# A change to a kernel

A Trainium2 kernel in raw Bass. Each change is traced through the code before it is run; then its result is given, and at the end why.

## The inputs

From the reference program:

~~~python
D_MODEL = 1024
BATCH = 1
SEQ = 512
DEPTH = 2
DEC_BATCH = 8
DEC_SEQ = 8
PAST_LEN = 256
PAGE_SIZE = 128
N_HEADS_A = 8
HEAD_DIM_A = 64
WIDTH_A = N_HEADS_A * HEAD_DIM_A
Q_BLOCK = 128
WIDTH_B = 512
N_BLOCKS_B = 8
BLOCK_B = WIDTH_B // N_BLOCKS_B
CONV_B = 4
LRU_C = 8.0
WIDTH_C = 512
CONV_C = 3
N_BRANCH = 3
FFN_HIDDEN = 2816
RMS_EPS = 1e-6
IN_SIZES = (WIDTH_A, WIDTH_A, WIDTH_A, N_HEADS_A, WIDTH_B, WIDTH_B, WIDTH_C, WIDTH_C, WIDTH_C, N_BRANCH * D_MODEL)
N_IN = 3 * WIDTH_A + N_HEADS_A + 2 * WIDTH_B + 3 * WIDTH_C + N_BRANCH * D_MODEL
N_MIX = WIDTH_A + WIDTH_B + WIDTH_C
kernel_name = 'fox_rglru_shortconv_macaron_step'
~~~

The reference program's inputs, by name, type and shape:

~~~text
x_prompt: float32 [1, 512, 1024]
x_sample: float32 [8, 8, 1024]
cache_k: float32 [20, 2, 128, 8, 64]
cache_v: float32 [20, 2, 128, 8, 64]
cache_logf: float32 [20, 2, 128, 8]
state_lru_h: float32 [8, 2, 512]
state_lru_conv: float32 [8, 2, 3, 512]
state_sc_conv: float32 [8, 2, 2, 512]
page_table: int32 [8, 2]
ffn1_norm: float32 [2, 1024]
ffn1_w_in: float32 [2, 1024, 5632]
ffn1_w_out: float32 [2, 2816, 1024]
mix_norm: float32 [2, 1024]
w_in: float32 [2, 1024, 7176]
b_forget: float32 [2, 8]
q_norm: float32 [2, 64]
k_norm: float32 [2, 64]
lru_conv_w: float32 [2, 4, 512]
lru_conv_b: float32 [2, 512]
lru_wa: float32 [2, 8, 64, 64]
lru_ba: float32 [2, 512]
lru_wx: float32 [2, 8, 64, 64]
lru_bx: float32 [2, 512]
lru_lambda: float32 [2, 512]
sc_conv_w: float32 [2, 3, 512]
w_branch: float32 [2, 1536, 1024]
w_out: float32 [2, 1024, 1024]
ffn2_norm: float32 [2, 1024]
ffn2_w_in: float32 [2, 1024, 5632]
ffn2_w_out: float32 [2, 2816, 1024]
~~~

## The kernel

This version passes the check below. Parts that the changes do not touch are left out, as marked.

~~~python
from contextlib import ExitStack
import concourse.bass as bass
import numpy as np
from concourse import mybir
F32 = mybir.dt.float32
F32R = mybir.dt.float32r
BF16 = mybir.dt.bfloat16
I32 = mybir.dt.int32
ALU = mybir.AluOpType
ACT = mybir.ActivationFunctionType
AX = mybir.AxisListType
P = 128
D = 1024
KD = D // P
DEPTH = 2
SEQ = 512
QB = SEQ // P
SB, ST = 8, 8
NS = SB * ST
N = SEQ + NS
HF = N // 2
H, HD = 8, 64
PAIRS = H // 2
# ... lines 24 to 26 left out
PAGE = 128
NPG = 2
PAST = NPG * PAGE
N_IN = 3 * WID + H + 2 * WID + 3 * WID + 3 * D
COL_Q, COL_K, COL_V, COL_F = 0, WID, 2 * WID, 3 * WID
# ... lines 32 to 37 left out
XB, XCW = UB - HB_, UC - HC_
SB0, SC0 = HB_ + SEQ, HC_ + SEQ
R_CW, R_CB, R_BA, R_BX, R_LAM, R_SW, R_H0, R_CS, R_SS, NR = 0, 4, 5, 6, 7, 8, 11, 19, 43, 59
O_HP, O_CP, O_SP, O_HS, O_CS, O_SS, NO = 0, 1, 4, 6, 14, 38, 54
# ... lines 42 to 56 left out
    def slot(self, k):
        return (self.first_tile + k) % 4
    def turn(self, k, layer, step=0):
        whole = self.plan["layer_tiles"] // 4
        return layer * whole + step * (self.tiles // 4) + (self.plan["before"] + self.first_tile + k) // 4
# ... lines 62 to 92 left out
def build(nc, t_in, t_out):
    S, plan = make_plan()
    with ExitStack() as ctx:
        ctx.enter_context(nc.allow_non_contiguous_dma(reason="one value per partition: forget biases"))
        def sem(name):
            return ctx.enter_context(nc.semaphore(name))
        def sb(name, shape, dt=F32, where=ctx):
            return where.enter_context(nc.sbuf_tensor(name, shape, dt))
        ps = [ctx.enter_context(nc.psum_tensor(f"ps{i}", [P, 2, 512], F32)) for i in range(4)]
        x = sb("x", [P, KD, N])
        hh = sb("hh", [P, KD, N], F32R)
        hl = sb("hl", [P, KD, N], F32R)
# ... lines 105 to 108 left out
        identb = sb("identb", [P, P], BF16)
        maskd = sb("maskd", [P, P], BF16)
# ... lines 111 to 125 left out
        small = sb("small", [P, 64])
        tmp = [sb(f"tmp{i}", [P, UB + 1]) for i in range(7)]
        ident = const[:, C_ID:C_ID + P]
# ... lines 129 to 136 left out
            rowsg = sb("rowsg", [26, DEPTH, P], F32, m)
            cmask = sb("cmask", [P, 2 * P], F32, m)
            spt = [sb(f"spt{i}", [P, DEPTH, 4], F32, m) for i in range(5)]
        with ExitStack() as m:
            yout = sb("yout", [P, 5, D], F32, m)
        with ExitStack() as m:
            o = sb("o", [P, 12, N], F32, m)
            with ExitStack() as m2:
# ... lines 145 to 151 stand in the diff
                kp = sb("kp", [P, N], F32, m2)
                cp = sb("cp", [96, SEQ], BF16, m2)
                ck = sb("ck", [96, SEQ], BF16, m2)
                cq = [sb(f"cq{i}", [96, SEQ], BF16, m2) for i in range(2)]
                rhss = sb("rhss", [P, 3 * P], F32, m2)
                lhss = sb("lhss", [P, P], F32, m2)
                qeo = [sb(f"qeo{i}", [P, P], F32, m2) for i in range(2)]
                cs = sb("cs", [P, PAST + ST], F32, m2)
                lfp = sb("lfp", [P, NPG, 2 * NS], F32, m2)
                lf = sb("lf", [F_W, N], F32, m2)
                vp = sb("vp", [P, 5, P], F32, m2)
                vtok = sb("vtok", [P, 5, WID], F32, m2)
                kout = sb("kout", [P, 5, P], F32, m2)
                lfo = sb("lfo", [P, 5, H], F32, m2)
# ... lines 166 to 181 left out
        x_loaded = sem("x_loaded")
        in_loaded, pages_loaded = sem("in_loaded"), sem("pages_loaded")
        unit_loaded = [sem(f"unit_loaded{i}") for i in range(2)]
        hi_ready, lo_ready = sem("hi_ready"), sem("lo_ready")
        filled = [sem(f"filled{i}") for i in range(4)]
        freed = [sem(f"freed{i}") for i in range(4)]
        consts_ready = sem("consts_ready")
        pre_done = sem("pre_done")
        sq_ready, sq_added = sem("sq_ready"), sem("sq_added")
        rstd_ready, hh_ready, h_ready = sem("rstd_ready"), sem("hh_ready"), sem("h_ready")
        by_ready, gelu_ready, gate_ready = sem("by_ready"), sem("gelu_ready"), sem("gate_ready")
        silu_ready, a_ready = sem("silu_ready"), sem("a_ready")
        wf_loaded, wf_hi, wf_ready = sem("wf_loaded"), sem("wf_hi"), sem("wf_ready")
# ... lines 195 to 205 stand in the diff
        m_ready = sem("m_ready")
        y_stored = sem("y_stored")
        def wait_apart(eng, what, value):
            if not isinstance(value, int):
                value = eng.snap(value)
                eng.compute_val(value)
            eng.wait_ge(pre_done, 1)
            eng.wait_ge(what, value)
        def cols(k):
            return ps[k][:, :, 0:HF]
        def chunk(buf, at):
# ... lines 217 to 222 stand in the diff
            if rowwise:
                return wraw[:, u, j * 4 * P:(j + 1) * 4 * P].rearrange("p (k c) -> p k c", c=P)
            return wraw[:, u, :].rearrange("p (k c) -> p k c", c=256)[:, :, j * P:(j + 1) * P]
        def split_tile(buf, j, rowwise=False):
            n = 4 if rowwise else KD
            return buf[:, j, 0:n * P].rearrange("p (k c) -> p k c", c=P)
        def ahead(st, k):
            k2 = k + 2
            rowwise = st is S["pair"] and k2 in (6, 7)
# ... lines 232 to 234 left out
        def _(sp):
# ... lines 236 to 240 left out
            for n, name in enumerate(("q_norm", "k_norm")):
                for e in range(2):
                    sp.dma_start(rowsg[24 + n:25 + n, :, HD * e:HD * (e + 1)], t_in[name].rearrange("(a l) d -> a l d", a=1)).then_inc(in_loaded, 16)
# ... lines 244 to 255 left out
            def load(st, k, L, i, *parts):
# ... lines 257 to 260 left out
                for name, k0, kc, c0, nc_ in parts:
                    src = t_in[name].rearrange("l (k p) n -> l p k n", p=P)[bass.ds(L, 1), :, k0:k0 + kc, bass.ds(c0, nc_)]
# ... lines 263 to 279 left out
            def past_forgets(L):
                norm = S["ffn1norm"]
                wait_apart(sp, filled[norm.slot(0)], norm.turn(0, L) + 1)
                sp.wait_ge(pages_loaded, 16)
                for s in range(SB):
                    for g in range(NPG):
                        page = sp.value_load(pages[0:1, s * NPG + g:s * NPG + g + 1], min_val=0, max_val=t_in["cache_k"].shape[0] - 1)
                        src = t_in["cache_logf"][bass.ds(page, 1), bass.ds(L, 1), :, :].rearrange("a b t h -> (a b t) h")
                        sp.dma_start(lfp[:, g, s * H:(s + 1) * H], src).then_inc(lfp_loaded, 16)
            with sp.Fori(0, DEPTH) as L:
                sp.wait_ge(wf_ready, L + 1)
                for e in range(2):
                    src = t_in["w_in"].rearrange("l (k p) n -> l p k n", p=P)[bass.ds(L, 1), :, :, COL_F:COL_F + H]
                    sp.dma_start(wfr[:, :, H * e:H * (e + 1)], src.rearrange("l p k n -> p (l k) n")).then_inc(wf_loaded, 16)
                ffn("ffn1", L)
                fv = S["fv"]
                for k in range(2):
                    load(fv, k, L, 0, ("w_in", 0, KD, COL_V + 256 * k, 256))
                pr = S["pair"]
                with sp.Fori(0, PAIRS) as p:
                    def pages_of(name):
                        for s in range(SB):
                            for g in range(NPG):
                                page = sp.value_load(pages[0:1, s * NPG + g:s * NPG + g + 1], min_val=0, max_val=t_in["cache_k"].shape[0] - 1)
                                src = t_in[name].rearrange("a l t h d -> a l t (h d)")[bass.ds(page, 1), bass.ds(L, 1), :, bass.ds(p * P, P)]
                                sp.dma_start(kv[:, s * NPG + g, :], src.rearrange("a b t n -> (a b t) n")).then_inc(kv_loaded, 16)
# ... lines 306 to 312 stand in the diff
                            sp.dma_start(wab[HD * e:HD * (e + 1), j, HD * e:HD * (e + 1)], src).then_inc(wab_loaded, 16)
                    pages_of("cache_k")
                    load(pr, 3, L, p, ("w_in", 0, KD, p * P + COL_SB, P))
                    wait_apart(sp, filled[pr.slot(8)], pr.turn(8, L, p) + 1)
                    pages_of("cache_v")
                mg = S["merge"]
                with sp.Fori(0, mg.steps) as i:
# ... lines 320 to 322 left out
                with sp.Fori(0, 2) as i:
                    for k in range(2):
                        load(S["out"], k, L, i, ("w_out", 0, KD, i * 512 + 256 * k, 256))
                ffn("ffn2", L)
            sp.wait_ge(lo_ready, 2 * DEPTH * plan["layer_units"] - 2 + AHEAD)
            src = t_in["w_out"].rearrange("l (k p) n -> l p k n", p=P)[0, :, :, 0:256]
            sp.dma_start(wraw[:, 0, :].rearrange("p (k c) -> p k c", c=256), src).then_inc(unit_loaded[0], 32)
# ... lines 330 to 342 left out
        def _(pe):
            def wait_psum(st, k, L, i=0):
                pe.wait_ge(freed[st.slot(k)], st.turn(k, L, i))
# ... lines 346 to 357 left out
            def plain(st, k, w, chunks, rhs_hi, rhs_lo, L, i=0, before=None):
                wait_weights(st, w, L, i)
                wait_psum(st, k, L, i)
                project(st.slot(k), w, chunks, rhs_hi, rhs_lo, before=before).then_inc(filled[st.slot(k)], 1)
# ... lines 362 to 414 left out
            with pe.Fori(0, DEPTH) as L:
# ... lines 416 to 449 left out
                for g in range(NPG):
                    last = pe.transpose(ps[fv.slot(3)][:, 0, g * P:(g + 1) * P], lfp[:, g, :], ident)
                pe.wait_ge(rstd_ready, L + 1)
                for b in range(5):
                    tok = slice(b * P, b * P + P) if b < 4 else slice(N - P, N)
                    out = ps[fv.slot(3)][:, 1, b * P:(b + 1) * P] if b < 4 else ps[fv.slot(3)][:, 0, 2 * P:3 * P]
                    last = pe.transpose(out, tmp[6][:, tok], ident)
# ... lines 457 to 463 left out
                for b in range(5):
                    tok = slice(b * P, b * P + P) if b < 4 else slice(N - P, N)
                    last = pe.transpose(ps[fv.slot(7)][:, 0, b * H:(b + 1) * H], lf[0:H, tok], ident[0:H, 0:H])
                last.then_inc(filled[fv.slot(7)], 1)
                pr = S["pair"]
                with pe.Fori(0, PAIRS) as p:
                    it = L * PAIRS + p
                    plain(pr, 0, 0, range(KD), hh, hl, L, p)
                    plain(pr, 1, 1, range(KD), hh, hl, L, p)
                    plain(pr, 2, 2, range(KD), hh, hl, L, p)
                    for k in (3, 4):
                        pe.wait_ge(qk_squared, it * 2 + (k - 2))
                        wait_psum(pr, k, L, p)
                        for half in range(2):
                            last = pe.matmul(ps[pr.slot(k)][:, half, 0:HF], bones, tmp[k - 3][:, half * HF:half * HF + HF], start=True, stop=True)
                        last.then_inc(filled[pr.slot(k)], 1)
                    plain(pr, 5, 3, range(KD), hh, hl, L, p)
                    plain(pr, 6, 4, range(KD), hh, hl, L, p)
                    pe.wait_ge(kv_loaded, it * 512 + 256)
                    for k in (7, 8):
                        wait_psum(pr, k, L, p)
                        for g in range(8):
# ... lines 486 to 505 stand in the diff
                    out = ps[pr.slot(13)][:, 0, :]
                    pe.matmul(out[:, 0:3 * P], lhss[:], rhss[:], start=True, stop=False, skip_group_check=True)
                    pe.matmul(out[:, PAST:PAST + P], identb[:], masks[:], start=False, stop=False, skip_group_check=True)
                    for q in qeo:
# ... lines 510 to 522 stand in the diff
                        wait_psum(pr, k, L, p)
                        for half in range(2):
                            last = pe.matmul(ps[pr.slot(k)][:, half, 0:XB // 2], wab[:, k - 15, :],
                                             tmp[3][:, half * (XB // 2):(half + 1) * (XB // 2)], start=True, stop=True)
                        last.then_inc(filled[pr.slot(k)], 1)
                    offs = [0, P, 3 * P, 6 * P]
                    koffs = [0, 4 * P, 7 * P, 9 * P]
                    def transposed(e, k0):
                        pe.wait_ge(prob_ready, it * 3 + (e + 1))
                        for kb in range(QB):
                            k = k0 + kb // 2
                            if kb % 2 == 0:
                                wait_psum(pr, k, L, p)
                            for qb in range(kb, QB):
                                last = pe.transpose(ps[pr.slot(k)][:, kb % 2, (qb - kb) * P:(qb - kb + 1) * P],
# ... lines 538 to 551 stand in the diff
                    for c in range(3):
                        last = pe.transpose(ps[pr.slot(19)][:, 0, c * P:(c + 1) * P], probs[:, c * P:(c + 1) * P], ident)
                    last.then_inc(filled[pr.slot(19)], 1)
                    wait_weights(pr, 6, L, p)
                    wait_psum(pr, 20, L, p)
# ... lines 557 to 576 stand in the diff
                for t in range(4):
                    last = pe.transpose(ps[st.slot(0)][0:NO, 0, t * P:(t + 1) * P], fout[:, t, :], ident)
                last.then_inc(filled[st.slot(0)], 1)
                mg = S["merge"]
                with pe.Fori(0, mg.steps) as i:
                    for b in range(3):
                        for j in range(2):
                            plain(mg, 4 * b + j, 4 * b + j, range(KD), hh, hl, L, i)
                        pe.wait_ge(o_ready, L * 12 + 4 * (b + 1))
                        for j in range(2, 4):
                            plain(mg, 4 * b + j, 4 * b + j, range(4 * b, 4 * b + 4), oh, ol, L, i)
                with pe.Fori(0, 2) as i:
                    for k in range(4):
                        plain(S["out"], k, k, range(KD), mh, ml, L, i, before=(lambda c: pe.wait_ge(m_ready, L * 8 + (c + 1))) if k == 0 else None)
                ffn("ffn2", 2, L)
                for g in range(plan["tiles_used"], plan["layer_tiles"]):
                    pe.wait_ge(freed[g % 4], L * (plan["layer_tiles"] // 4) + (PRE_TILES + g) // 4)
                    pe.transpose(ps[g % 4][:, 0, 0:P], ident, ident).then_inc(filled[g % 4], 1)
            post = DEPTH * plan["layer_tiles"] + PRE_TILES
            last_st = S["ffn2"][-1][1]
            for k in range(4):
                pe.wait_ge(freed[last_st.slot(k)], last_st.turn(k, DEPTH - 1, 1) + 1)
            for b in range(5):
# ... lines 600 to 602 left out
                for c in range(KD):
                    last = pe.transpose(ps[g % 4][:, c // 4, (c % 4) * P:(c % 4 + 1) * P], x[:, c, tok], ident)
                last.then_inc(filled[g % 4], 1)
        @block.scalar
        def _(act):
            def wait_tile(st, k, L, i=0):
                act.wait_ge(filled[st.slot(k)], st.turn(k, L, i) + 1)
            def split_ahead(st, w, k, L, i=0, into=whi):
                if k is not None:
                    wait_tile(st, k, L, i)
                u, j, rowwise = ahead(st, w)
                base = st.first_unit + u
                slot = base % 2
                act.wait_ge(unit_loaded[slot], L * (plan["layer_units"] // 2 * 32) + i * (st.units // 2 * 32) + (base // 2 + 1) * 32)
                act.activation(split_tile(into, j, rowwise), raw_tile(slot, j, rowwise), ACT.Copy).then_inc(hi_ready, 1)
# ... lines 618 to 676 left out
            with act.Fori(0, DEPTH) as L:
# ... lines 678 to 693 left out
                for u in range(2):
                    k = (1, 4)[u]
                    wait_tile(fv, k, L)
                    for b in range(5):
                        if b == 4:
                            wait_tile(fv, k + 1, L)
                        ins = act.activation(vtok[:, b, u * 256:(u + 1) * 256],
# ... lines 701 to 708 left out
                with act.Fori(0, PAIRS) as p:
                    it = L * PAIRS + p
                    def free(k):
                        return freed[pr.slot(k)]
                    for k in (0, 1):
                        split_ahead(pr, k, k, L, p)
                        act.wait_ge(free(k), pr.turn(k, L, p) + 1)
                        act.activation(tmp[k][:, 0:N], (qp, kp)[k][:], ACT.Square).then_inc(qk_squared, 1)
                    split_ahead(pr, 2, 2, L, p)
                    for k in (3, 4):
                        wait_tile(pr, k, L, p)
                        act.activation(two(tmp[k - 3][:, 0:N]), cols(pr.slot(k)), ACT.Sqrt, bias=eps[:, 0:1]).then_inc(free(k), 1)
                    split_ahead(pr, 3, 5, L, p)
                    act.activation(two(chunk(o, p + 4)), cols(pr.slot(5)), ACT.Copy).then_inc(free(5), 1)
                    split_ahead(pr, 4, 6, L, p)
                    act.activation(two(tmp[5][:, 0:N]), cols(pr.slot(6)), ACT.Copy).then_inc(free(6), 1)
                    for k in (7, 8):
                        wait_tile(pr, k, L, p)
                        act.activation(kpt[:, (k - 7) * 1024:(k - 6) * 1024], ps[pr.slot(k)][:, :, :].rearrange("p b n -> p (b n)"), ACT.Copy)\
# ... lines 728 to 769 stand in the diff
                    act.activation(chunk(o, p + 4), chunk(o, p + 4), ACT.Gelu_apprx_tanh).then_inc(gelu_ready, 1)
                    act.wait_ge(root_in, it + 1)
# ... lines 772 to 788 stand in the diff
                wait_tile(st, 0, L)
                act.wait_ge(f_ready, L + 1)
                for c in range(12):
                    act.activation(oh[:, c, :], o[:, c, :], ACT.Copy).then_inc(oh_ready, 1)
                act.activation(frow[:, :], ps[st.slot(0)][0:NO, 0, :], ACT.Copy).then_inc(freed[st.slot(0)], 1)
                mg = S["merge"]
                with act.Fori(0, mg.steps) as i:
                    for b in range(3):
                        for j in range(4):
                            k = 4 * b + j
                            split_ahead(mg, k, k, L, i)
                            if j < 2:
                                act.wait_ge(freed[mg.slot(k)], mg.turn(k, L, i) + 1)
# ... lines 802 to 807 left out
                for g in range(plan["tiles_used"], plan["layer_tiles"]):
                    act.wait_ge(filled[g % 4], L * (plan["layer_tiles"] // 4) + (PRE_TILES + g) // 4 + 1)
                    act.activation(small[:, 60:61], ps[g % 4][:, 0, 0:1], ACT.Copy).then_inc(freed[g % 4], 1)
# ... lines 811 to 817 left out
        def _(dve):
            def wait_tile(st, k, L, i=0):
                dve.wait_ge(filled[st.slot(k)], st.turn(k, L, i) + 1)
            def split_ahead(st, w, L, i=0, hi=whi, lo=wlo):
                u, j, rowwise = ahead(st, w)
                slot = (st.first_unit + u) % 2
                dve.wait_ge(hi_ready, st.unit(0, L, i) * 2 + (w + 3))
                dve.tensor_tensor(split_tile(lo, j, rowwise), raw_tile(slot, j, rowwise), split_tile(hi, j, rowwise).bitcast(F32),
                                  ALU.subtract).then_inc(lo_ready, 1)
# ... lines 827 to 925 left out
            with dve.Fori(0, DEPTH) as L:
# ... lines 927 to 992 left out
                with dve.Fori(0, PAIRS) as p:
                    it = L * PAIRS + p
                    def free(k):
                        return freed[pr.slot(k)]
# ... lines 997 to 1012 left out
                    bx, norm = ps[pr.slot(2)], tmp[6]
# ... lines 1014 to 1027 left out
                    for par in range(2):
                        for e in range(2):
                            hs = slice(HD * e, HD * (e + 1))
                            dst = qeo[par][hs, :].rearrange("p (a b h q) -> p a b h q", b=2, h=2, q=ST)[:, :, par, e, :]
                            src = qp[hs, SEQ:N].rearrange("p (a b q) -> p a b q", b=2, q=ST)[:, :, par, :]
                            ins = dve.tensor_copy(dst, src)
                    ins.then_inc(qk_ready, 1)
                    def taps(out, u, n, w0, kw, bias):
                        if bias is None:
                            dve.tensor_scalar(out[:, 0:n], u[:, 0:n], prow[:, w0:w0 + 1], None, ALU.mult)
                        else:
                            dve.tensor_scalar(out[:, 0:n], u[:, 0:n], prow[:, w0:w0 + 1], prow[:, bias:bias + 1], ALU.mult, ALU.add)
                        for j in range(1, kw):
                            dve.drain()
                            ins = dve.scalar_tensor_tensor(out=out[:, 0:n], in0=u[:, j:j + n], scalar=prow[:, w0 + j:w0 + j + 1],
                                                           in1=out[:, 0:n], op0=ALU.mult, op1=ALU.add)
                        return ins
                    split_ahead(pr, 3, L, p)
# ... lines 1046 to 1098 stand in the diff
                        .then_inc(root_in, 1)
                    dve.tensor_tensor(I_[:, 0:XB], I_[:, 0:XB], XC_[:, 0:XB], ALU.mult)
                    wait_tile(pr, 20, L, p)
                    sbp = ps[pr.slot(20)]
                    oc = o[:, bass.ds(p + 8, 1), :].rearrange("p a n -> p (a n)")
                    dve.tensor_tensor(oc[:, 0:HF], uc[:, 0:HF], sbp[:, 0, 0:HF], ALU.mult)
                    dve.tensor_tensor(oc[:, HF:SEQ], uc[:, HF:SEQ], sbp[:, 1, 0:SEQ - HF], ALU.mult)
                    ocs = o[:, bass.ds(p + 8, 1), SEQ:N].rearrange("p a (s t) -> p (a s) t", t=ST)
                    dve.tensor_tensor(ocs, sequences(uc, SC0, STEP_C, 0, ST), sbp[:, 1, SEQ - HF:HF].rearrange("p (s t) -> p s t", t=ST), ALU.mult).then_inc(free(20), 1)
                    split_ahead(pr, 6, L, p)
                    split_ahead(pr, 7, L, p)
                    dve.drain()
                    dve.wait_ge(root_ready, it + 1)
                    dve.tensor_tensor(I_[:, 0:XB], I_[:, 0:XB], T_[:, 0:XB], ALU.mult)
                    dve.tensor_tensor(small[:, 48:56], one_each(A, 0), prow[:, R_H0:R_H0 + SB], ALU.mult)
                    dve.drain()
                    dve.tensor_tensor(one_each(I_, 0), one_each(I_, 0), small[:, 48:56], ALU.add)
# ... lines 1116 to 1119 left out
                    dve.wait_ge(gelu_ready, it + 1)
# ... lines 1121 to 1168 left out
        def _(pool):
# ... lines 1170 to 1179 left out
            with pool.Fori(0, DEPTH) as L:
                add_squares(L * 24 + 8)
                fv, pr, st = S["fv"], S["pair"], S["state"]
                for k in (1, 2, 4, 5):
                    wait_apart(pool, freed[fv.slot(k)], fv.turn(k, L) + 1)
                dst = t_out["prompt_v"].rearrange("a l (b p) h d -> l p (a b) (h d)", p=P)[bass.ds(L, 1)]
                pool.dma_start(dst.rearrange("l p b n -> p (l b) n"), vtok[:, 0:4, :]).then_inc(v_stored, 16)
                dst = t_out["sample_v"].rearrange("s l t h d -> l s t (h d)")[bass.ds(L, 1)].rearrange("l s t n -> (l s) t n")
                pool.dma_start(dst, vtok[NS:P, 4, :]).then_inc(v_stored, 16)
                wait_apart(pool, freed[fv.slot(7)], fv.turn(7, L) + 1)
                dst = t_out["prompt_logf"].rearrange("a l (b p) h -> l p (a b) h", p=P)[bass.ds(L, 1)]
                pool.dma_start(dst.rearrange("l p b n -> p (l b) n"), lfo[:, 0:4, :]).then_inc(lf_stored, 16)
                dst = t_out["sample_logf"].rearrange("s l t h -> l s t h")[bass.ds(L, 1)].rearrange("l s t n -> (l s) t n")
                pool.dma_start(dst, lfo[NS:P, 4, :]).then_inc(lf_stored, 16)
# ... lines 1194 to 1200 stand in the diff
                    pool.dma_start(dst.rearrange("l s t n -> (l s) t n"), kout[NS:P, 4, :])\
                        .then_inc(k_stored, 16)
                wait_apart(pool, freed[st.slot(0)], st.turn(0, L) + 1)
                for name, r, n in (("prompt_lru_h", O_HP, 1), ("prompt_lru_conv", O_CP, HB_), ("prompt_sc_conv", O_SP, HC_),
                                   ("sample_lru_h", O_HS, SB), ("sample_lru_conv", O_CS, HB_), ("sample_sc_conv", O_SS, HC_)):
                    out = t_out[name]
                    if len(out.shape) == 3:
                        dst = out[:, bass.ds(L, 1), :].rearrange("s l n -> (s l) n")
                        pool.dma_start(dst, frow[r:r + n, :]).then_inc(f_stored, 16)
                    elif name.startswith("prompt"):
                        dst = out[:, bass.ds(L, 1), :, :].rearrange("s l r n -> (s l r) n")
                        pool.dma_start(dst, frow[r:r + n, :]).then_inc(f_stored, 16)
                    else:
                        dst = out[:, bass.ds(L, 1), :, :].rearrange("s l r n -> (s l) r n")
                        pool.dma_start(dst, frow[r:r + n * SB, :]).then_inc(f_stored, 16)
# ... lines 1216 to 1248 left out
def kernel(**inputs):
# ... lines 1250 to 1256 left out
    t_in = {name[3:]: nc.dram_tensor(name, a.shape, _mybir.dt.from_np(a.dtype), kind="ExternalInput").ap()
            for name, a in arrays.items()}
    t_out = {name: nc.dram_tensor(f"out_{name}", shape, _mybir.dt.float32, kind="ExternalOutput").ap()
# ... lines 1260 to 1263 left out
~~~

## The check

Each version is built for the chip and then run in the instruction-level simulator with its race detector on. The run must end, and the outputs must be finite and agree with the reference within bounds. A version can fail by a data race, a semaphore race, a deadlock, NaN or inf, wrong values, a read of memory that it has not written, or a refusal by the build. The simulator fills memory that was never written with NaN and refuses most reads of bytes that still belong to an earlier tile.

## Change 1, to the kernel above

~~~diff
--- before.py
+++ after.py
@@ -145,7 +145,7 @@
                 kv = sb("kv", [P, SB * NPG, P], F32, m2)
                 kpt = sb("kpt", [P, SB * PAST], F32, m2)
                 prob = [sb(f"prob{i}", [P, 10 * P], F32, m2) for i in range(2)]
-                probt = sb("probt", [P, 10 * P], F32, m2)
+                probt = [sb("probt", [P, 10 * P], F32, m2), kpt[:, 6 * P:16 * P]]
                 probs = sb("probs", [P, 3 * P], F32, m2)
                 probst = sb("probst", [P, 3 * P], F32, m2)
                 qp = sb("qp", [P, N], F32, m2)
@@ -195,11 +195,12 @@
         lfp_loaded, lfp_ready = sem("lfp_loaded"), sem("lfp_ready")
         absz_ready, expz_ready, logf_ready = sem("absz_ready"), sem("expz_ready"), sem("logf_ready")
         v_stored, k_stored, lf_stored, f_stored = sem("v_stored"), sem("k_stored"), sem("lf_stored"), sem("f_stored")
+        sample_pv, sample_rows = sem("sample_pv"), sem("sample_rows")
         kv_loaded, wab_loaded = sem("kv_loaded"), sem("wab_loaded")
         qk_squared, qk_ready = sem("qk_squared"), sem("qk_ready")
         xc_ready = sem("xc_ready")
         max_ready, exp_ready, prob_ready = sem("max_ready"), sem("exp_ready"), sem("prob_ready")
-        pv_done, vp_ready = sem("pv_done"), sem("vp_ready")
+        logits_ready, vp_ready = sem("logits_ready"), sem("vp_ready")
         gates_ready, root_in, root_ready = sem("gates_ready"), sem("root_in"), sem("root_ready")
         f_ready = sem("f_ready")
         oh_ready, o_ready = sem("oh_ready"), sem("o_ready")
@@ -217,6 +218,13 @@
             return buf[:, bass.ds(at, 1), :].rearrange("p a n -> p (a n)")
         def norm_gain(L, at):
             return gains[:, bass.ds(L, 1), bass.ds(at, 1)].rearrange("p l n -> p (l n)")
+        LOGIT_ORDER = ((0, 2, 3, 1), (1, 0, 2, 3))
+        def logits(e, qb):
+            pr = S["pair"]
+            if qb == 1:
+                return ps[pr.slot(10)][:, e, 0:2 * P]
+            own = ps[pr.slot((9, 11)[e])]
+            return own[:, 1, :] if qb == 3 else own[:, 0, 0:P] if qb == 0 else own[:, 0, P:4 * P]
         def two(ap):
             return ap.rearrange("p (b n) -> p b n", b=2)
         def raw_tile(u, j, rowwise=False):
@@ -306,7 +314,7 @@
                     load(pr, 0, L, p, ("w_in", 0, KD, p * P + COL_Q, P), ("w_in", 0, KD, p * P + COL_K, P))
                     load(pr, 1, L, p, ("w_in", 0, KD, p * P + COL_BX, P), ("w_in", 0, KD, p * P + COL_BY, P))
                     load(pr, 2, L, p, ("w_in", 0, KD, p * P + COL_SC, P), ("w_in", 0, KD, p * P + COL_SX, P))
-                    wait_apart(sp, filled[pr.slot(21)], pr.turn(21, L, p) - 5)
+                    wait_apart(sp, filled[pr.slot(23)], pr.turn(23, L, p) - 5)
                     for j, name in enumerate(("lru_wa", "lru_wx")):
                         for e in range(2):
                             src = t_in[name][bass.ds(L, 1), bass.ds(p * 2 + e, 1), :, :].rearrange("a b i j -> (a b i) j")
@@ -486,20 +494,25 @@
                             last = pe.transpose(ps[pr.slot(k)][:, g // 4, (g % 4) * P:(g % 4 + 1) * P], kv[:, (k - 7) * 8 + g, :], ident)
                         last.then_inc(filled[pr.slot(k)], 1)
                     pe.wait_ge(qk_ready, it + 1)
-                    for e in range(2):
-                        for qb in range(QB):
-                            k = 9 + 2 * e + qb // 2
-                            if qb % 2 == 0:
-                                wait_psum(pr, k, L, p)
-                            n = (qb + 1) * P
-                            out = ps[pr.slot(k)][:, qb % 2, :]
+                    for k in (9, 10, 11):
+                        wait_psum(pr, k, L, p)
+                    for qb in range(QB):
+                        n = (qb + 1) * P
+                        qs = slice(qb * P, (qb + 1) * P)
+                        for e in range(2):
                             hs = slice(HD * e, HD * (e + 1))
-                            qs = slice(qb * P, (qb + 1) * P)
-                            pe.matmul(out[:, 0:n], qp[hs, qs], kp[hs, 0:n], start=True, stop=False)
-                            pe.matmul(out[:, 0:n], cq[e][:, qs], ck[:, 0:n], start=False, stop=False)
-                            last = pe.matmul(out[:, qb * P:n], identb[:], maskd[:], start=False, stop=True)
-                            if qb % 2:
-                                last.then_inc(filled[pr.slot(k)], 1)
+                            pe.matmul(logits(e, qb), qp[hs, qs], kp[hs, 0:n], start=True, stop=False, skip_group_check=True)
+                        for e in range(2):
+                            pe.matmul(logits(e, qb), cq[e][:, qs], ck[:, 0:n], start=False, stop=False, skip_group_check=True)
+                        for e in range(2):
+                            last = pe.matmul(logits(e, qb)[:, qb * P:n], identb[:], maskd[:], start=False, stop=True, skip_group_check=True)
+                            if qb == 3:
+                                last.then_inc(filled[pr.slot((9, 11)[e])], 1)
+                        if qb == 1:
+                            last.then_inc(filled[pr.slot(10)], 1)
+                        elif qb < 3:
+                            last.then_inc(logits_ready, 1)
+                    plain(pr, 12, 5, range(KD), hh, hl, L, p)
                     wait_psum(pr, 13, L, p)
                     for k in (7, 8):
                         pe.wait_ge(freed[pr.slot(k)], pr.turn(k, L, p) + 1)
@@ -510,13 +523,14 @@
                         pe.matmul(out[:, PAST:PAST + P], q[:], kp[:, N - P:N], start=False, stop=False, skip_group_check=True)
                     for s in range(SB):
                         quad = slice(32 * (s // 2), 32 * (s // 2) + 32)
-                        pe.matmul(out[quad, 0:PAST], qeo[s % 2][:, quad], kpt[:, s * PAST:(s + 1) * PAST],
-                                  start=False, stop=(s == SB - 1), skip_group_check=True, tile_position=(0, quad.start))
-                    pe.transpose(ps[pr.slot(13)][:, 0, 3 * P:4 * P], kp[:, N - P:N], ident)
+                        last = pe.matmul(out[quad, 0:PAST], qeo[s % 2][:, quad], kpt[:, s * PAST:(s + 1) * PAST],
+                                         start=False, stop=(s == SB - 1), skip_group_check=True, tile_position=(0, quad.start))
+                    last.then_inc(filled[pr.slot(13)], 1)
+                    wait_psum(pr, 14, L, p)
+                    pe.transpose(ps[pr.slot(14)][:, 0, 0:P], kp[:, N - P:N], ident)
                     for b in range(4):
-                        last = pe.transpose(ps[pr.slot(13)][:, 1, b * P:(b + 1) * P], kp[:, b * P:(b + 1) * P], ident)
-                    last.then_inc(filled[pr.slot(13)], 1)
-                    plain(pr, 14, 5, range(KD), hh, hl, L, p)
+                        last = pe.transpose(ps[pr.slot(14)][:, 1, b * P:(b + 1) * P], kp[:, b * P:(b + 1) * P], ident)
+                    last.then_inc(filled[pr.slot(14)], 1)
                     pe.wait_ge(xc_ready, it + 1)
                     pe.wait_ge(wab_loaded, it * 64 + 64)
                     for k in (15, 16):
@@ -538,14 +552,14 @@
                                                     prob[e][:, offs[qb] + kb * P:offs[qb] + (kb + 1) * P], ident)
                             if kb % 2:
                                 last.then_inc(filled[pr.slot(k)], 1)
-                    def weighted(e):
-                        k = (18, 23)[e]
-                        pe.wait_ge(freed[pr.slot(k)], pr.turn(k, L, p) + 1)
+                    def weighted():
+                        for k in (18, 22):
+                            pe.wait_ge(freed[pr.slot(k)], pr.turn(k, L, p) + 1)
                         for kb in range(QB):
-                            last = pe.matmul(ps[pr.slot(21)][HD * e:HD * (e + 1), 0, kb * P:SEQ], vp[:, kb, HD * e:HD * (e + 1)],
-                                             probt[:, koffs[kb]:koffs[kb] + (QB - kb) * P], start=(kb == 0), stop=(kb == QB - 1),
-                                             skip_group_check=True)
-                        return last
+                            for e in range(2):
+                                pe.matmul(ps[pr.slot(23)][HD * e:HD * (e + 1), 0, kb * P:SEQ], vp[:, kb, HD * e:HD * (e + 1)],
+                                          probt[e][:, koffs[kb]:koffs[kb] + (QB - kb) * P], start=(kb == 0), stop=(kb == QB - 1),
+                                          skip_group_check=True)
                     transposed(0, 17)
                     pe.wait_ge(prob_ready, it * 3 + 3)
                     wait_psum(pr, 19, L, p)
@@ -557,20 +571,31 @@
                     project(pr.slot(20), 6, range(4), hh, hl, stop=False)
                     wait_weights(pr, 7, L, p)
                     project(pr.slot(20), 7, range(4, KD), hh, hl, start=False).then_inc(filled[pr.slot(20)], 1)
+                    transposed(1, 21)
                     pe.wait_ge(vp_ready, it + 1)
-                    wait_psum(pr, 21, L, p)
-                    weighted(0).then_inc(pv_done, 1)
-                    transposed(1, 22)
+                    wait_psum(pr, 23, L, p)
                     pe.wait_ge(freed[pr.slot(19)], pr.turn(19, L, p) + 1)
                     pe.wait_ge(kv_loaded, it * 512 + 512)
-                    out = ps[pr.slot(21)][:, 1, :]
-                    pe.matmul(out[:, 0:P], vp[:, 4, :], probst[:, 2 * P:3 * P], start=True, stop=False, skip_group_check=True)
-                    for s in range(SB):
-                        rs = slice(16 * s, 16 * s + 16)
+                    out = ps[pr.slot(23)][:, 1, :]
+                    own = vp[:, 4:5, :].to_broadcast([P, 2, P])
+                    pe.matmul(out[:, 0:2 * P].rearrange("p (a n) -> p a n", a=2), probst[:, 2 * P:3 * P], own,
+                              start=True, stop=False, skip_group_check=True)
+                    for par in range(2):
                         for g in range(NPG):
-                            pe.matmul(out[:, rs], kv[:, s * NPG + g, :], probst[:, g * P + 16 * s:g * P + 16 * s + 16],
-                                      start=False, stop=(s == SB - 1 and g == NPG - 1), skip_group_check=True)
-                    weighted(1).then_inc(filled[pr.slot(21)], 1)
+                            for i in range(4):
+                                s = 2 * i + par
+                                quad = slice(32 * i, 32 * i + 32)
+                                last = pe.matmul(out[quad, par * P:(par + 1) * P], probst[:, g * P + 32 * i:g * P + 32 * i + 32],
+                                                 kv[:, s * NPG + g, :], start=False, stop=(g == NPG - 1), skip_group_check=True,
+                                                 tile_position=(0, 32 * i))
+                    last.then_inc(sample_pv, 1)
+                    weighted()
+                    pe.wait_ge(sample_rows, it + 1)
+                    for par in range(2):
+                        dst = out[:, 2 * P:3 * P].rearrange("p (i b c) -> p i b c", b=2, c=16)[:, :, par, :]
+                        pick = ident.rearrange("p (i b c) -> p i b c", b=2, c=16)[:, :, par, :]
+                        last = pe.matmul(dst, probs[:, par * P:(par + 1) * P], pick, start=(par == 0), stop=True, skip_group_check=True)
+                    last.then_inc(filled[pr.slot(23)], 1)
                 st = S["state"]
                 pe.wait_ge(f_ready, L + 1)
                 wait_apart(pe, freed[st.slot(0)], st.turn(0, L))
@@ -728,42 +753,48 @@
                             .then_inc(free(k), 1)
                     for e in range(2):
                         act.wait_ge(max_ready, it * 3 + (e + 1))
-                        for qb in range(QB):
-                            k = 9 + 2 * e + qb // 2
+                        for qb in LOGIT_ORDER[e]:
                             n = (qb + 1) * P
                             off = (0, P, 3 * P, 6 * P)[qb]
-                            ins = act.activation(prob[e][:, off:off + n], ps[pr.slot(k)][:, qb % 2, 0:n], ACT.Exp,
+                            ins = act.activation(prob[e][:, off:off + n], logits(e, qb)[:, 0:n], ACT.Exp,
                                                  bias=small[:, 4 * e + qb:4 * e + qb + 1], accum_out=small[:, 16 + 4 * e + qb:17 + 4 * e + qb])
-                            if qb % 2:
-                                ins.then_inc(free(k), 1)
+                            if (e, qb) == (0, 3):
+                                ins.then_inc(free(9), 1)
+                            elif (e, qb) == (1, 1):
+                                ins.then_inc(free(10), 1)
+                            elif (e, qb) == (1, 3):
+                                ins.then_inc(free(11), 1)
+                            elif (e, qb) == (0, 1):
+                                ins.then_inc(exp_ready, 1)
+                    split_ahead(pr, 5, 12, L, p)
                     act.wait_ge(max_ready, it * 3 + 3)
                     act.activation(probs[:], ps[pr.slot(13)][:, 0, 0:3 * P], ACT.Exp, bias=small[:, 8:9], accum_out=small[:, 24:25])\
-                        .then_inc(exp_ready, 1)
-                    act.activation(kout[:, 4, :], ps[pr.slot(13)][:, 0, 3 * P:4 * P], ACT.Copy)
-                    act.activation(kout[:, 0:4, :].rearrange("p b n -> p (b n)"), ps[pr.slot(13)][:, 1, :], ACT.Copy).then_inc(free(13), 1)
-                    split_ahead(pr, 5, 14, L, p)
+                        .then_inc(free(13), 1)
+                    wait_tile(pr, 14, L, p)
+                    act.activation(kout[:, 4, :], ps[pr.slot(14)][:, 0, 0:P], ACT.Copy)
+                    act.activation(kout[:, 0:4, :].rearrange("p b n -> p (b n)"), ps[pr.slot(14)][:, 1, :], ACT.Copy).then_inc(free(14), 1)
                     for k in (15, 16):
                         wait_tile(pr, k, L, p)
                         act.activation(tmp[(4, 1)[k - 15]][:, 0:XB].rearrange("p (b n) -> p b n", b=2), ps[pr.slot(k)][:, :, 0:XB // 2],
                                        ACT.Sigmoid, bias=prow[:, R_BA + (k - 15):R_BA + 1 + (k - 15)]).then_inc(free(k), 1)
                     act.wait_ge(free(16), pr.turn(16, L, p) + 1)
-                    act.wait_ge(free(14), pr.turn(14, L, p) + 1)
+                    act.wait_ge(free(12), pr.turn(12, L, p) + 1)
                     act.activation(tmp[0][:, 0:XB], tmp[4][:, 0:XB], ACT.Exp, scale=nbias[:, 0:1])
                     act.activation(tmp[5][:, 0:XB], tmp[4][:, 0:XB], ACT.Tanh, scale=nbias[:, 1:2])
                     act.drain()
                     act.activation(tmp[4][:, 0:XB], tmp[0][:, 0:XB], ACT.Square).then_inc(gates_ready, 1)
-                    def copy_pt(k0):
+                    def copy_pt(e, k0):
                         for kb in range(QB):
                             k = k0 + kb // 2
                             if kb % 2 == 0:
                                 wait_tile(pr, k, L, p)
                             w = (QB - kb) * P
                             off = (0, 4 * P, 7 * P, 9 * P)[kb]
-                            ins = act.activation(probt[:, off:off + w], ps[pr.slot(k)][:, kb % 2, 0:w], ACT.Copy)
+                            ins = act.activation(probt[e][:, off:off + w], ps[pr.slot(k)][:, kb % 2, 0:w], ACT.Copy)
                             if kb == 1:
                                 ins.then_inc(free(k), 1)
                         ins.then_inc(free(k0 + 1), 1)
-                    copy_pt(17)
+                    copy_pt(0, 17)
                     act.wait_ge(by_ready, it + 1)
                     wait_tile(pr, 19, L, p)
                     act.activation(probst[:], ps[pr.slot(19)][:, 0, 0:3 * P], ACT.Copy).then_inc(free(19), 1)
@@ -772,17 +803,18 @@
                     act.activation(tmp[5][:, 0:XB], tmp[5][:, 0:XB], ACT.Sqrt, bias=eps[:, 1:2]).then_inc(root_ready, 1)
                     split_ahead(pr, 6, 20, L, p)
                     split_ahead(pr, 7, 20, L, p)
-                    act.wait_ge(pv_done, it + 1)
-                    copy_pt(22)
-                    wait_tile(pr, 21, L, p)
+                    copy_pt(1, 21)
+                    act.wait_ge(sample_pv, it + 1)
+                    act.activation(probs[:, 0:2 * P], ps[pr.slot(23)][:, 1, 0:2 * P], ACT.Copy).then_inc(sample_rows, 1)
+                    wait_tile(pr, 23, L, p)
                     op = o[:, bass.ds(p, 1), :].rearrange("p a n -> p (a n)")
-                    act.activation(op[:, 0:SEQ], ps[pr.slot(21)][:, 0, :], ACT.Copy)
+                    act.activation(op[:, 0:SEQ], ps[pr.slot(23)][:, 0, :], ACT.Copy)
                     for e in range(2):
                         hs = slice(HD * e, HD * (e + 1))
-                        src = ps[pr.slot(21)][hs, 1, 0:P].rearrange("p (s c) -> p s c", c=16)[:, :, ST * e:ST * (e + 1)]
+                        src = ps[pr.slot(23)][hs, 1, 2 * P:3 * P].rearrange("p (s c) -> p s c", c=16)[:, :, ST * e:ST * (e + 1)]
                         dst = o[hs, bass.ds(p, 1), SEQ:N].rearrange("p a (s t) -> p (a s) t", t=ST)
                         ins = act.activation(dst, src, ACT.Copy)
-                    ins.then_inc(free(21), 1)
+                    ins.then_inc(free(23), 1)
                     act.wait_ge(k_stored, it * 32 + 32)
                 act.drain()
                 st = S["state"]
@@ -1046,53 +1078,66 @@
                     taps(tmp[3], u, XB, R_CW, CONV_B, R_CB).then_inc(xc_ready, 1)
                     dve.tensor_copy(fcol[:, O_CP:O_CP + HB_], u[:, SEQ:SEQ + HB_])
                     dve.tensor_copy(fcol[:, O_CS:O_CS + SB * HB_].rearrange("p (s r) -> p s r", r=HB_), sequences(u, SB0, STEP_B, ST, HB_))
-                    for e in range(2):
-                        for qb in range(QB):
-                            k = 9 + 2 * e + qb // 2
-                            if qb % 2 == 0:
-                                wait_tile(pr, k, L, p)
-                            dve.tensor_reduce(small[:, 32 + 4 * e + qb:33 + 4 * e + qb], ps[pr.slot(k)][:, qb % 2, 0:(qb + 1) * P], AX.X, ALU.max)
+                    sc_ = tmp[5]
+                    dve.wait_ge(free(6), pr.turn(6, L, p) + 1)
+                    dve.tensor_tensor(sc_[:, 0:N], sc_[:, 0:N], norm[:, 0:N], ALU.mult)
+                    dve.drain()
+                    dve.tensor_tensor(sc_[:, 0:N], sc_[:, 0:N], norm[:, 0:N], ALU.mult)
+                    def maximum(e, qb):
+                        return dve.tensor_reduce(small[:, 32 + 4 * e + qb:33 + 4 * e + qb], logits(e, qb)[:, 0:(qb + 1) * P], AX.X, ALU.max)
+                    def negated(e):
                         dve.drain()
                         dve.tensor_scalar(small[:, 4 * e:4 * e + 4], small[:, 32 + 4 * e:36 + 4 * e], -1.0, None, ALU.mult).then_inc(max_ready, 1)
-                    wait_tile(pr, 13, L, p)
-                    dve.tensor_reduce(small[:, 9:10], ps[pr.slot(13)][:, 0, 0:3 * P], AX.X, ALU.max)
-                    dve.drain()
-                    dve.tensor_scalar(small[:, 8:9], small[:, 9:10], -1.0, None, ALU.mult).then_inc(max_ready, 1)
-                    split_ahead(pr, 4, L, p)
-                    for e in range(2):
-                        dve.wait_ge(free(10 + 2 * e), pr.turn(10 + 2 * e, L, p) + 1)
+                    def scaled(e):
                         dve.reciprocal(small[:, 40 + 4 * e:44 + 4 * e], small[:, 16 + 4 * e:20 + 4 * e])
                         dve.drain()
                         for qb in range(QB):
                             off, n = (0, P, 3 * P, 6 * P)[qb], (qb + 1) * P
                             ins = dve.tensor_scalar(prob[e][:, off:off + n], prob[e][:, off:off + n], small[:, 40 + 4 * e + qb:41 + 4 * e + qb], None, ALU.mult)
                         ins.then_inc(prob_ready, 1)
+                    dve.wait_ge(logits_ready, it * 2 + 1)
+                    for e in range(2):
+                        maximum(e, 0)
+                    wait_tile(pr, 10, L, p)
+                    for e in range(2):
+                        maximum(e, 1)
+                    dve.wait_ge(logits_ready, it * 2 + 2)
+                    for e in range(2):
+                        maximum(e, 2)
+                    wait_tile(pr, 9, L, p)
+                    maximum(0, 3)
+                    negated(0)
+                    wait_tile(pr, 11, L, p)
+                    maximum(1, 3)
+                    negated(1)
+                    split_ahead(pr, 4, L, p)
                     dve.wait_ge(exp_ready, it + 1)
-                    dve.reciprocal(small[:, 10:11], small[:, 24:25])
-                    dve.drain()
-                    dve.tensor_scalar(probs[:], probs[:], small[:, 10:11], None, ALU.mult).then_inc(prob_ready, 1)
-                    dve.tensor_tensor(chunk(o, p + 4), chunk(o, p + 4), norm[:, 0:N], ALU.mult).then_inc(by_ready, 1)
-                    sc_ = tmp[5]
-                    dve.wait_ge(free(6), pr.turn(6, L, p) + 1)
-                    dve.tensor_tensor(sc_[:, 0:N], sc_[:, 0:N], norm[:, 0:N], ALU.mult)
-                    dve.drain()
-                    dve.tensor_tensor(sc_[:, 0:N], sc_[:, 0:N], norm[:, 0:N], ALU.mult)
-                    dve.drain()
-                    wait_tile(pr, 14, L, p)
-                    sx = ps[pr.slot(14)]
+                    scaled(0)
+                    dve.wait_ge(free(11), pr.turn(11, L, p) + 1)
+                    scaled(1)
+                    wait_tile(pr, 12, L, p)
+                    sx = ps[pr.slot(12)]
                     dve.memset(u[:, 0:HC_], 0.0)
                     cseq = u[:, SC0:SC0 + SB * STEP_C].rearrange("p (s c) -> p s c", c=STEP_C)
                     dve.tensor_tensor(u[:, HC_:HC_ + HF], sc_[:, 0:HF], sx[:, 0, 0:HF], ALU.mult)
                     dve.tensor_tensor(u[:, HC_ + HF:HC_ + SEQ], sc_[:, HF:SEQ], sx[:, 1, 0:SEQ - HF], ALU.mult)
                     dve.tensor_copy(cseq[:, :, 0:HC_], prow[:, R_SS:R_SS + SB * HC_].rearrange("p (s r) -> p s r", r=HC_))
                     dve.tensor_tensor(cseq[:, :, HC_:STEP_C], sc_[:, SEQ:N].rearrange("p (s t) -> p s t", t=ST),
-                                      sx[:, 1, SEQ - HF:HF].rearrange("p (s t) -> p s t", t=ST), ALU.mult).then_inc(free(14), 1)
+                                      sx[:, 1, SEQ - HF:HF].rearrange("p (s t) -> p s t", t=ST), ALU.mult).then_inc(free(12), 1)
+                    dve.tensor_tensor(chunk(o, p + 4), chunk(o, p + 4), norm[:, 0:N], ALU.mult).then_inc(by_ready, 1)
+                    wait_tile(pr, 13, L, p)
+                    dve.tensor_reduce(small[:, 9:10], ps[pr.slot(13)][:, 0, 0:3 * P], AX.X, ALU.max)
                     dve.drain()
+                    dve.tensor_scalar(small[:, 8:9], small[:, 9:10], -1.0, None, ALU.mult).then_inc(max_ready, 1)
+                    split_ahead(pr, 5, L, p)
+                    dve.wait_ge(free(13), pr.turn(13, L, p) + 1)
+                    dve.reciprocal(small[:, 10:11], small[:, 24:25])
+                    dve.drain()
+                    dve.tensor_scalar(probs[:], probs[:], small[:, 10:11], None, ALU.mult).then_inc(prob_ready, 1)
                     uc = kpt
                     taps(uc, u, XCW, R_SW, CONV_C, None)
                     dve.tensor_copy(fcol[:, O_SP:O_SP + HC_], u[:, SEQ:SEQ + HC_])
                     dve.tensor_copy(fcol[:, O_SS:O_SS + SB * HC_].rearrange("p (s r) -> p s r", r=HC_), cseq[:, :, ST:STEP_C])
-                    split_ahead(pr, 5, L, p)
                     A, I_, R_, T_, XC_ = tmp[0], tmp[1], tmp[4], tmp[5], tmp[3]
                     dve.wait_ge(gates_ready, it + 1)
                     dve.scalar_tensor_tensor(out=T_[:, 0:XB], in0=R_[:, 0:XB], scalar=1.0, in1=T_[:, 0:XB], op0=ALU.add, op1=ALU.mult)\
@@ -1194,7 +1239,7 @@
                 with pool.Fori(0, PAIRS) as p:
                     wait_apart(pool, filled[pr.slot(13)], pr.turn(13, L, p) + 1)
                     pool.tensor_copy(vp[:], vtok[:, :, bass.ds(p * P, P)]).then_inc(vp_ready, 1)
-                    wait_apart(pool, freed[pr.slot(13)], pr.turn(13, L, p) + 1)
+                    wait_apart(pool, freed[pr.slot(14)], pr.turn(14, L, p) + 1)
                     dst = t_out["prompt_k"].rearrange("a l (b p) h d -> l p (a b) (h d)", p=P)[bass.ds(L, 1), :, :, bass.ds(p * P, P)]
                     pool.dma_start(dst.rearrange("l p b n -> p (l b) n"), kout[:, 0:4, :]).then_inc(k_stored, 16)
                     dst = t_out["sample_k"].rearrange("s l t h d -> l s t (h d)")[bass.ds(L, 1), :, :, bass.ds(p * P, P)]
~~~

### Trace

**Step 1. The hunks in order.**
- `probt` becomes a pair. The second is the view `kpt[:, 6 * P:16 * P]`, columns 768 to 2047 of 2048.
- Semaphores: `sample_pv`, `sample_rows` and `logits_ready` are added; `pv_done` goes.
- `LOGIT_ORDER` and `logits(e, qb)` are added, placing logits in pair tiles 9, 10, 11.
- SP's wait on tile 21 becomes one on tile 23.
- PE logits: loop order becomes qb outer, e inner. Weight 5 moves to tile 12, sample logits stay in 13, K transposes go to 14.
- `weighted` handles both heads in tile 23. The second transposes use 21 and 22. The sample PV product is turned round, copied to `probs`, then picked through `ident`.
- ACT: exponentials follow `LOGIT_ORDER`. `copy_pt` takes e. A copy of sample rows is added.
- DVE: maxima interleave with the PE; scaling, convolution and sample maxima are reordered.
- Pool waits on tile 14 instead of 13 before storing K.

**Step 2. Does the `kpt` alias clash?** The first readers and writers are `kpt[:, s * PAST:(s + 1) * PAST]` on the PE (all 2048 columns), then `taps(uc, u, XCW, ...)` on DVE, with `uc = kpt`, then `copy_pt(1, 21)`. Taps start after `wait_tile(pr, 13, L, p)`, whose increment sits on the last sample matmul. `copy_pt` waits for tile 21, later in the PE's in-order stream. XCW covers 512 columns and 8 short sequences with halos, about 592, below 768. The next pair's writes to `kpt` come on ACT after `wait_tile(pr, 23, L, p)`, when `weighted` has finished. The alias holds.

**Step 3. Tile turns.** There are still 24 tiles, six turns of each slot. Tile 12 needs 8 freed, 13 needs 9, 14 needs 10, 15 needs 11, 16 needs 12 (DVE), 21 needs 17, 22 needs 18, 23 needs 19. ACT frees 9 at (0,3), 10 at (1,1), 11 at (1,3); 13 after the sample exponential; 14 after both `kout` copies. Each has one increment. Filling 10 before 9 and 11 is harmless, as these are three different slots.

**Step 4. Can the queues lock?** The PE fills 9 to 11, then 12, then waits for 9 to be freed. DVE needs only `logits_ready`, 10, 9 and 11 to reach `max_ready` `it * 3 + 2`. ACT then runs both heads, splits weight 7 after tile 12, and waits for `max_ready` 3. DVE reaches that after `exp_ready`, free(11), tile 12 and tile 13. DVE's `split_ahead(pr, 5, ...)` waits on ACT's split, placed before ACT's third maximum wait. PE tile 16 waits for DVE's free(12), reached without tile 16. For 23: `sample_pv` is raised before `sample_rows` is awaited, and ACT gets there after copying 21 and 22. No cycle appears.

**Step 5. SP's wait.** `pr.turn(23, L, p) - 5` is the previous pair's tile 23, one trip being six turns. The last reads of `kv` precede that fill, so new pages cannot overwrite live data.

**Step 6. Sample values.** The first matmul puts `probst` own-block times `vp` twice, in columns 0:128 and 128:256, over all 128 rows with start=True. For i=0, par=0, the quad is 0:32 and s=0. For i=3, par=1, it is 96:128 and s=7, at columns 128:256. Of 32 rows, only the parity's 16 are valid. `pick` selects columns (i, par, c) of the identity, so the output column q gets row q from the matching half. The par=0 matmul clears the bank's written bits, and par=1 lands on other strided columns whose bits are clear, so it overwrites. `ident`, `probs` and `kv` are F32 in SBUF, legal operands. Values agree.

**Step 7. Removed drains and moved reads.** The second `sc_` multiply loses its drain, but `negated` drains before `sc_` is read. The `u` writes lose theirs, but `dve.drain()` after the sample `tensor_reduce` precedes `taps`. `exp_ready` sits on (0,1), the last in `(0, 2, 3, 1)`, so all four sums of head 0 exist. Head 1 ends with (1,3), matching the wait on free(11). `probs` is rewritten by ACT after `sample_pv`, past the tile 19 transposes. These close.

**Step 8. Is PSUM shared during tile 23?** ACT reads bank 1 after `sample_pv` while `weighted` writes bank 0; the pick matmuls return to bank 1 only after `sample_rows`. These are separate banks, so this overlap is sound.

**Step 9. The same question for logits.** Placement for head 0: `own[:, 0, 0:P]` for qb=0, `own[:, 0, P:4 * P]` for qb=2, `own[:, 1, :]` for qb=3. So qb=0 and qb=2 share bank 0 of tile 9, and likewise of tile 11 for head 1. A start=True of qb=2 clears bits, not data, and qb=0's group is complete, so the sums survive.

The timing is different. After qb=0 the PE executes `last.then_inc(logits_ready, 1)`. DVE has `dve.wait_ge(logits_ready, it * 2 + 1)` and then `maximum(e, 0)` for both heads, reading columns 0:128 of bank 0. Meanwhile the PE goes through qb=1 in tile 10 and at once issues qb=2 into columns 128:512 of the same bank 0, on all four quadrants. Is there a PE wait between? `wait_psum` for 9, 10, 11 is done before the qb loop, and the loop body contains no wait. For p=0: `logits_ready` 1 releases DVE; the PE's qb=2 matmuls need nothing back from DVE. The same holds in every pair.

The bytes are disjoint, which does not help. The Trainium skill's page on PSUM says a PE write and a VectorE access to one bank and quadrant collide even at different columns, so guarding must be by bank rather than address.

**Step 10. Other early reads.** `maximum(e, 1)` follows tile 10's fill. `maximum(e, 2)` follows the second `logits_ready` and reads bank 0, while qb=3 writes bank 1. `maximum(0, 3)` reads tile 9 while the PE may write tile 11. ACT's head 0 reads follow `negated(0)`, after tile 9 is filled. Only the qb=0 reads are exposed.

**Step 11. Weighing.** Deadlock, values, aliasing and semaphore counts all close. What remains is the unordered pair: DVE `maximum(e, 0)` against PE qb=2 in bank 0 of tiles 9 and 11. Whether the two meet in time depends on how far DVE's earlier work has run, and a detector working on order rather than time would flag it in any case; one comparing bytes alone would not. The forecast is a PSUM bank conflict, met first in pair 0 of layer 0, with a pass as the alternative.

Verdict before the run: it fails with a data race (chance of passing: 32 in 100).

### Result

The version failed with a data race.

~~~text
PsumBankConflict: PSUM bank conflict (core 0): DVE READ(ps3) and the earlier PE WRITE(ps3) both use PSUM bank 6, partitions 0-31, and nothing orders them: the earlier instruction is PE instruction #3802 and engine DVE is only synchronized with PE instructions through #3791.
Prior Instruction I-4148 :  PE Matmult out=[dt.float32@ps3_set+384:[[1024, 128], [1, 128]]] in=[dt.bfloat16@maskd_set:[[128, 128], [1, 128]], dt.bfloat16@identb_set:[[128, 128], [1, 128]]] start_tensor_calc=False stop_tensor_calc=True tile_size=(128, 128) tile_position=(0, 0) 
Current Instruction I-8940 : DVE TensorReduce wait:S[logits_ready]>=R[DVE_tmp_8937] out=[dt.float32@small_set+32:[[64, 128], [1, 1]]] in=[dt.float32@ps3_set:[[1024, 128], [1, 128]]] op=AluOpType.max axis=AxisListType.X 
~~~

## Trying a fix

Step 9 found it: `small_set+32` is `maximum(0, 0)`; `ps3_set+384` is head 0's qb=2 mask matmul, PE #3802, past #3791, the last one synchronized. Reading qb=0 after the second `logits_ready` orders both heads behind bank 0's last write.

~~~diff
--- before.py
+++ after.py
@@ -1096,7 +1096,4 @@
                             ins = dve.tensor_scalar(prob[e][:, off:off + n], prob[e][:, off:off + n], small[:, 40 + 4 * e + qb:41 + 4 * e + qb], None, ALU.mult)
                         ins.then_inc(prob_ready, 1)
-                    dve.wait_ge(logits_ready, it * 2 + 1)
-                    for e in range(2):
-                        maximum(e, 0)
                     wait_tile(pr, 10, L, p)
                     for e in range(2):
@@ -1104,4 +1101,5 @@
                     dve.wait_ge(logits_ready, it * 2 + 2)
                     for e in range(2):
+                        maximum(e, 0)
                         maximum(e, 2)
                     wait_tile(pr, 9, L, p)
@@ -1139,4 +1137,5 @@
                     dve.tensor_copy(fcol[:, O_SP:O_SP + HC_], u[:, SEQ:SEQ + HC_])
                     dve.tensor_copy(fcol[:, O_SS:O_SS + SB * HC_].rearrange("p (s r) -> p s r", r=HC_), cseq[:, :, ST:STEP_C])
+                    dve.drain()
                     A, I_, R_, T_, XC_ = tmp[0], tmp[1], tmp[4], tmp[5], tmp[3]
                     dve.wait_ge(gates_ready, it + 1)
~~~

After count `it * 2 + 2` the PE writes only bank 1 of tiles 9 and 11, and each `negated(e)` still follows all maxima of its own head. No wait cycle is added. The drain closes a second gap: `split_ahead(pr, 5, L, p)` now precedes `taps(uc, ...)`, so tile 20 no longer proves `uc` finished before `oc` reads it. A hidden fault in the sample product or left-out lines remains the main risk. Chance of passing: 80 in 100.

The patched version passed the check.

The pass confirms that no unordered access remains for the checker; the version was not run on a chip. The patch cures the fault and keeps the layout, giving up the overlap of `maximum(e, 0)` with PE's qb=1 and qb=2. A PE wait before qb=2 on a signal after both `maximum(e, 0)` reads would also order them; that was not run. The first `logits_ready` increment now has no wait of its own. The forecast's claim about tile 20 rests on the left-out `wait_weights`, and no run tested the drain alone.

## Why change 1 failed

The rule comes from the message and the Trainium skill's PSUM page: engines must be ordered by bank and quadrant, not by bytes. Before the change qb=0 and qb=1 lay in separate banks of a tile, and DVE read them only after `filled`, when both were complete. The fault is real on a chip too when the accesses overlap in time: the skill page reports `PSUM_COLLISION` and wrong reads even at disjoint columns.

The trace in hindsight. Step 9 decided it, by finding qb=0 and qb=2 in one bank with no PE wait between; step 10 rightly left only the qb=0 reads exposed. The result settles step 11's doubt: for two engines in PSUM the checker goes by order, bank and quadrant, not bytes.

Step 7 is incomplete. `split_ahead(pr, 5, L, p)` used to follow `taps(uc, ...)`, so its `lo_ready`, needed for weight 7 and hence tile 20, likely ordered `uc` before the `oc` reads. The change moves it ahead. The patched version adds `dve.drain()` after the taps and the copies into `fcol`; whether the checker would object without it was not run. Step 2's 592 rests partly on left-out lines.

To carry over. When a change signals a consumer before a whole PSUM tile is filled, map each piece to its bank and quadrants and check that every other engine's access to them, even at other columns, is ordered before or after the consumer's access.
